# A change to a kernel

A Trainium2 kernel in raw Bass. Each change is traced through the code before it is run; then its result is given, and at the end why.

## The inputs

From the reference program:

~~~python
D_MODEL = 1024
BATCH = 1
SEQ = 512
DEPTH = 1
MEM_LEN = 256
MIX_WIDTH = D_MODEL
GDN_HEADS = 4
GDN_HEAD_DIM = 128
GDN_WIDTH = GDN_HEADS * GDN_HEAD_DIM
CFM_WIDTH = MIX_WIDTH - GDN_WIDTH
GDN_SHORT_CONV = 4
CHUNK = 64
CFM_KERNEL = 31
XATTN_HEADS = 4
XATTN_HEAD_DIM = D_MODEL // XATTN_HEADS
D_FF = 2816
FFN_CONV = 3
EPS = 1e-6
IN_COLS = 4 * GDN_WIDTH + 2 * GDN_HEADS + 2 * CFM_WIDTH
DEPTH_2 = 2
N_A_LAYERS = DEPTH_2 // 2
N_B_LAYERS = DEPTH_2 - N_A_LAYERS
RET_HEADS = 4
RET_QK_DIM = 256
RET_V_DIM = 512
RET_WIDTH = RET_HEADS * RET_V_DIM
RET_QK_WIDTH = RET_HEADS * RET_QK_DIM
RET_CHUNK = 128
ROPE_BASE = 10000.0
SB_HEADS = 8
SB_QK_DIM = 128
SB_V_DIM = 256
SB_QK_WIDTH = SB_HEADS * SB_QK_DIM
SB_WIDTH = SB_HEADS * SB_V_DIM
SB_BLOCK = 128
_drawn_inputs = setup_inputs
def setup_inputs(seed=0):
    out = dict(first_inputs(seed))
    for name, value in second_inputs(seed + 1).items():
        if name != "x":
            out[name + "_2"] = value
    return out
def setup_inputs(seed=0):
    import zlib
    import numpy as np
    out = dict(_drawn_inputs(seed))
    spreads = {}
    factors = {'cfm_ln_b': 3.114,
     'ffn_conv_b': 2.749,
     'ret_norm_post_2': 5.823,
     'kv_norm_2': 6.609,
     'sb_norm_pre_2': 6.175,
     'sb_norm_post_2': 6.991}
    for name, (base, spread) in spreads.items():
        noise = np.random.default_rng([zlib.crc32(name.encode()), seed]).standard_normal(out[name].shape)
        drawn = base * np.exp(spread * noise) if base else spread * noise
        out[name] = __import__('jax').numpy.asarray(drawn.astype(out[name].dtype))
    for name, factor in factors.items():
        out[name] = (out[name] * factor).astype(out[name].dtype)
    return out
~~~

## The kernel

This version passes the check below. Parts that the changes do not touch are left out, as marked.

~~~python
from contextlib import ExitStack
import numpy as np
import concourse.bass as bass
from concourse import mybir
F32 = mybir.dt.float32
F32R = mybir.dt.float32r
ALU = mybir.AluOpType
ACT = mybir.ActivationFunctionType
AXX = mybir.AxisListType.X
T = 512
NB = 4
EPS = 1e-6
# ... lines 13 to 38 left out
    def wait_ge(self, sem, value):
        if self.had.get(sem.name, 0) < value:
            self.had[sem.name] = value
            self.e.wait_ge(sem, value)
class Dry:
    def __init__(self):
        self.n = 0
    def wait_ge(self, *a, **k):
        return self
    def then_inc(self, *a, **k):
        return self
    matmul = transpose = activation = tensor_tensor = tensor_scalar = scalar_tensor_tensor = wait_ge
    tensor_copy = tensor_reduce = reciprocal = bn_stats = bn_aggr = memset = dma_start = wait_ge
# ... lines 52 to 54 left out
        self.both = first, last
# ... lines 56 to 111 left out
def program(nc, A, out):
    root = ExitStack()
    with root:
# ... lines 115 to 133 left out
        RC = alloc(root, "rc", [128, 16])
# ... lines 135 to 149 left out
        with ExitStack() as ph:
# ... lines 151 to 163 left out
            SMV = alloc(ph, "smv", [128, 160])
# ... lines 165 to 225 left out
        ab = SMV[:, 0:32].rearrange("p (b c) -> p b c", c=8)
        def sv(i, n=16):
            return SMV[:, 32 + i * 16:32 + i * 16 + n]
        def sv3(i):
            return sv(i).rearrange("p (b h) -> p b h", h=4)
# ... lines 231 to 260 left out
        def by_head(i, p):
            return sv3(i)[:, :, 2 * p:2 * p + 2].rearrange("p b h -> p h b")
# ... lines 263 to 278 left out
        wabh, wabl, lgt, lgp, dcv, dca = (
            sig(n) for n in ("wab_hi", "wab_lo", "logit_sbuf", "logit_ps", "decay_vec", "decay_act"))
        vtp, vts = sig("v_tok_ps"), sig("v_tok")
        gmm, gdv, gac, ggp = (sig(n) for n in ("gdn_ps", "gdn_vec", "gdn_act", "gdn_pool"))
# ... lines 283 to 293 left out
        signals = [d_prm, d_prs, xsum, d_cst, d_wab, d_mem, d_cm, d_ch, d_cs, d_dd, d_sb, *d_x, *d_h, *d_w, hi, lo, used, xh, xl,
                   x2h, x2l, sq, sa, cs, ms, pw, dg, rw, rb, hs, zero, hvp, yr, cv, cva, wabh, wabl, lgt, lgp, dcv, dca, vtp, vts,
                   gmm, gdv, gac, ggp, memh, meml, memq, mems, glv, gla, tpd, tpa, tpp, kmv, vma, gtv, gta, lnv, lna, lnp,
# ... lines 297 to 346 left out
        def tensor_program(e):
# ... lines 348 to 362 left out
            def beat():
                bg.tick()
                fg.tick()
                side.tick()
# ... lines 367 to 476 left out
            t.then_inc(*lgp("ab"))
# ... lines 478 to 481 left out
            def logits():
# ... lines 483 to 487 left out
                rel[7] = [(dcv, "ab")]
                yield
            def decay():
                yield
                pe.wait_ge(*dcv["g"])
# ... lines 493 to 495 left out
                one(b[:, 16:32], BLK, sv(1), False, True).then_inc(*gmm("cum"))
                rel[6] = [(dcv, "cum")]
                yield
                b = bank(6)
                pe.wait_ge(*dcv["cum"])
                e.transpose(b[0:16, 0:128], sv(3), IDN[:]).then_inc(*gmm("g16"))
                rel[6] = [(dcv, "g16")]
                yield
                for p in range(2):
                    for h in range(2):
                        b = bank(6 + h)
                        pe.wait_ge(*dcv["g16"])
# ... lines 508 to 511 left out
                        t.then_inc(*gmm(("grow", p, h)))
                        rel[6 + h] = [(dcv, ("diff", p, h)), (dca, ("ea", p, h))]
                    yield
                yield
            def chain(p):
# ... lines 517 to 525 left out
                t.then_inc(*gmm((p, "kk")))
# ... lines 527 to 534 left out
                t.then_inc(*gmm((p, "cs")))
# ... lines 536 to 551 left out
                t.then_inc(*gmm((p, "qk")))
# ... lines 553 to 559 left out
                t.then_inc(*gmm((p, "tl")))
                rel[A_] = [(gac, (p, "tl", 0))]
                yield
                for n_ in range(5):
# ... lines 564 to 570 left out
                    t.then_inc(*gmm((p, "lt", n_)))
# ... lines 572 to 580 left out
                    t.then_inc(*gmm((p, "tt", n_)))
                    rel[B_] = [(gdv, (p, "tt", n_ + 1))]
                    if n_ < 4:
# ... lines 584 to 588 left out
                        t.then_inc(*gmm((p, "tx", n_)))
                        rel[A_] = [(gac, (p, "tl", n_ + 1))]
                    yield
                for h in range(2):
# ... lines 593 to 596 left out
                    t.then_inc(*gmm((p, "keys", h)))
                    rel[KBANK[p][h]] = [(gdv, (p, "keys", h))]
                yield
                for h in range(2):
# ... lines 601 to 609 left out
                    t.then_inc(*gmm((p, "u", h)))
                    rel[KBANK[p][h]] = [(gac, (p, "u", h))]
                yield
                for par in range(2):
# ... lines 614 to 621 left out
                    t.then_inc(*gmm((p, "w", par)))
# ... lines 623 to 626 left out
                for n in range(8):
# ... lines 628 to 634 left out
                    t.then_inc(*gmm((p, "ws", n)))
# ... lines 636 to 641 left out
                    if n < 7:
# ... lines 643 to 646 left out
                        t.then_inc(*gmm((p, "kv", n)))
# ... lines 648 to 652 left out
                    t.then_inc(*gmm((p, "o", n)))
# ... lines 654 to 1084 left out
        def scalar_program(e):
# ... lines 1086 to 1088 left out
            def beat(n=1):
                for _ in range(n):
                    bg.tick()
                    fg.tick()
                    side.tick()
                    gp.tick()
            def ahead(n):
                while st["hi"] < min(n, NS):
                    j = st["hi"]
                    ac.wait_ge(*d_w[j % NRAW][j])
                    if j >= NSPL:
                        ac.wait_ge(*used[j - NSPL])
                    e.activation(SH[j % NSPL][:], RAW[j % NRAW][:], ACT.Copy).then_inc(*hi(j))
                    st["hi"] += 1
            def square(key, dst, src, *after):
                for w in after:
                    ac.wait_ge(*w)
                e.activation(dst, src, ACT.Square).then_inc(*sq(key))
            def y_square(b, k, src, *after):
                if k == 0 and b > 1:
                    ac.wait_ge(*rw[("h", b - 1)])
                if k == 3:
                    ac.wait_ge(*sa[("y", b, 1)])
                square(("y", b, k), SQ[(k - 1) % 2][:] if k else SA[:], src, *after)
            def y_half_square(b, k, hf, src, *after):
                if hf:
                    ac.wait_ge(*(sa[("y", b, k)] if k < 7 and b < 5 else cs[("y", b, 0)]))
                else:
                    ac.wait_ge(*sa[("y", b, 3 if k < 6 else 2)])
                square(("y", b, k, hf), half(SQ, k % 4), src, *after)
            def y_rstd(b, hf):
                ac.wait_ge(*zero["eps"])
                ac.wait_ge(*cs[("y", b, hf)])
                if b > 1:
                    ac.wait_ge(*yv[("y", b - 1, "n", 7, 1)])
                e.activation(YR[:, TH[hf]], PS[7][:, TH[hf]], ACT.Ln, scale=1.0 / 1024, bias=EPB[:]).then_inc(
                    *yr((b, hf, "ln")))
                ac.wait_ge(*yr[(b, hf, "ln")])
                e.activation(YR[:, TH[hf]], YR[:, TH[hf]], ACT.Exp, scale=-0.5).then_inc(*yr((b, hf)))
            def h_square(b, k, hf):
                if hf:
                    ac.wait_ge(*(sa if k in H_PAIR[b] else cs)[("h", b, k, 0)])
                ac.wait_ge(*hv[(b, k, hf)])
                square(("h", b, k, hf), hsq(k), H[:, k, TH[hf]])
            def tile_hi(b, k, hf, g, dst, s, key, free):
                ac.wait_ge(*hv[(b, k, hf)])
                ac.wait_ge(*free)
                e.activation(dst[:, k, TH[hf]], H[:, k, TH[hf]], ACT.Copy, scale=prm(g[0], g[1] + k)).then_inc(
                    *s((key, k, hf)))
            ac.wait_ge(*d_prm["prm"])
            e.preload_act_table_set("natural_log_exp_and_others")
            for k in range(8):
                ac.wait_ge(*d_x[k][k])
                e.activation(XH[:, k, :], xt(k), ACT.Copy, scale=prm("norm_g", k)).then_inc(*xh(("x", k)))
                for n in {0: (1,), 1: (2,), 3: (3,), 7: (4,)}.get(k, ()):
                    ahead(n)
                square(("x", k), xsq(k), xt(k))
            ac.wait_ge(*d_wab["wab"])
            e.activation(WABH[:], WAB, ACT.Copy).then_inc(*wabh(0))
            ac.wait_ge(*zero["eps"])
            ac.wait_ge(*cs["x"])
            e.activation(RB[:], PS[7][:], ACT.Ln, scale=1.0 / 1024, bias=EPB[:]).then_inc(*yr(("x", "ln")))
            ac.wait_ge(*yr[("x", "ln")])
            e.activation(RB[:], RB[:], ACT.Exp, scale=-0.5).then_inc(*yr("x"))
            ac.wait_ge(*d_prs["prs"])
            def conv_act(n):
                p, i = n // 6, n % 6
                tile = (i // 2) * 4 + 2 * p + i % 2
                dst = QKS[p][:, i, :] if i < 4 else hd(R2[p], i - 4)
                ac.wait_ge(*cv[(n, 3)])
                if p == 0:
                    ac.wait_ge(*xl[("x", 7)])
                e.activation(dst, CA[n % 2][:], ACT.Silu).then_inc(*cva(tile))
            def decay():
                yield
                ac.wait_ge(*dcv["cum"])
                e.activation(sv(5), sv(3), ACT.Exp).then_inc(*dca("eg"))
                ac.wait_ge(*dcv["rest"])
                e.activation(sv(7), sv(7), ACT.Exp).then_inc(*dca("ekd"))
                yield
# ... lines 1169 to 1175 stand in the diff
                    yield
                relu_exp(1)
                yield
            def relu_exp(p):
                ac.wait_ge(*dcv[("diff", p, 1)])
                e.activation(UA[p], UA[p], ACT.Relu, scale=-1.0).then_inc(*dca(("relu", p)))
                ac.wait_ge(*dca[("relu", p)])
                e.activation(UA[p], UA[p], ACT.Exp, scale=-1.0).then_inc(*dca(("dec", p)))
            def chain(p):
                QK = QKS[p]
                yield
                for h in range(2):
                    ac.wait_ge(*cva[2 * p + h])
                    e.activation(hd(R1[p], h), QK[:, h, :], ACT.Square).then_inc(*gac((p, "sq", h)))
                yield
                for _ in range(4):
                    yield
                ac.wait_ge(*gmm[(p, "tl")])
                e.activation(UT[p], PS[KBANK[p][0]][:], ACT.Copy).then_inc(*gac((p, "tl", 0)))
                yield
                for n_ in range(5):
                    yield
                    if n_ < 4:
                        ac.wait_ge(*gmm[(p, "tx", n_)])
                        e.activation(UT[p], PS[KBANK[p][0]][:], ACT.Copy).then_inc(*gac((p, "tl", n_ + 1)))
                    yield
                yield
                for h in range(2):
                    ac.wait_ge(*gmm[(p, "u", h)])
                    e.activation(hd(R3[p], h), PS[KBANK[p][h]][:], ACT.Copy).then_inc(*gac((p, "u", h)))
                yield
                for par in range(2):
                    ac.wait_ge(*gmm[(p, "w", par)])
                    dst = R1[p].rearrange("p (g q c) -> p g q c", q=2, c=64)[:, :, par, :]
                    e.activation(dst, g3(PS[KBANK[p][par]][:]), ACT.Copy).then_inc(*gac((p, "w", par)))
                yield
                for _ in range(16):
                    yield
                for h in range(2):
                    ac.wait_ge(*gmm[(p, "o", 7)])
                    e.activation(QK[:, h, :], PS[6 + h][:], ACT.Copy).then_inc(*gac((p, "ot", h)))
            def mem():
                for k in range(8):
                    ac.wait_ge(*d_mem["mem"])
                    e.activation(MXH[:, k, :], mt(k), ACT.Copy, scale=prm("mem_g", k)).then_inc(*memh(("m", k)))
                    if k > 2:
                        ac.wait_ge(*mems[k - 2])
                    e.activation(MSQR[k % 2] if k else MSUM[:], mt(k), ACT.Square).then_inc(*memq(k))
                    yield
                for _ in range(3):
                    yield
            tmps = [KQ[:, 2, :], KQ[:, 3, :]]
            def taps_gp(c):
                for j in range(31):
                    w = prm("cw", c * 31 + j)
                    src = CP[:, c, 2 + j:2 + j + T]
                    ac.wait_ge(*glv[(c, "glu")])
                    if j == 0:
                        e.activation(ACC[:, c, :], src, ACT.Identity, scale=w, bias=prm("cb", c)).then_inc(*tpa((c, 0)))
                    else:
                        if j >= 3:
                            ac.wait_ge(*tpp[(c, j - 2)])
                        elif c == ON_GP[1]:
                            ac.wait_ge(*tpp[(ON_GP[0], 28 + j)])
                        if "switch" in gpb:
                            ac.wait_ge(*cva[11])
                        gpb[("tmp", c, j)], gpb["last"] = tmps[j % 2], (c, j)
                        e.activation(tmps[j % 2], src, ACT.Copy, scale=w).then_inc(*tpa((c, j)))
                    yield
            gpb.pop("switch", 0)
            ahead(7)
# ... lines 1247 to 1261 stand in the diff
            beat(3)
            ahead(10)
            bg.add(chain(0))
            def glu(c, j):
                beat(3)
                ahead(j + 5)
                if c == 0:
                    conv_act(4)
                    conv_act(5)
                ac.wait_ge(*glv[(c, "sg")])
                e.activation(VF[:], VF[:], ACT.Sigmoid).then_inc(*gla(c))
                beat(3)
                ahead(j + 6)
                if c in ON_GP:
                    gp.add(taps_gp(c))
            glu(0, 6)
            side.add(mem())
            glu(1, 8)
            for n in range(6, 12):
                beat(3)
                ahead(9 + n)
                conv_act(n)
                if n == 10:
                    fg.add(chain(1))
            gpb["switch"] = gpb["last"]
            tmps[:] = [CA[0][:], CA[1][:]]
            glu(2, 16)
            glu(3, 18)
            def cfm_norm():
                for _ in range(6):
                    yield
                for c in range(4):
                    ac.wait_ge(*lnv[("xc", c)])
                    if c < 2:
                        ac.wait_ge(*onp[(1, "cs")])
                    e.activation(CSQ[c][:], ACC[:, c, :], ACT.Square).then_inc(*lnq(c))
                for _ in range(8):
                    yield
            def cfm_tail(c):
                ac.wait_ge(*lnv[("sc", c)])
                e.activation(ACC[:, c, :], ACC[:, c, :], ACT.Silu, bias=prm("lb", c)).then_inc(*lna(c))
                ac.wait_ge(*lna[c])
                ac.wait_ge(*used[39])
                e.activation(X2H[:, 4 + c, :], ACC[:, c, :], ACT.Copy).then_inc(*x2h(("2mix", 4 + c)))
            def gdn_out(p):
                if p:
                    yield
                if p:
                    ac.wait_ge(*onp[(0, "cs")])
                for h in range(2):
                    ac.wait_ge(*gac[(p, "ot", h)])
                    e.activation(SQ[h][:], QKS[p][:, h, :], ACT.Square).then_inc(*onq((p, h)))
                for _ in range(4):
                    yield
            def head_hi(k):
                ac.wait_ge(*onv[(k // 2, "fin", k % 2)])
                e.activation(X2H[:, k, :], GT[:, k, :], ACT.Copy).then_inc(*x2h(("2mix", k)))
            def mem_v(cg, j):
                for tb in range(2):
                    ac.wait_ge(*used[j + 3 if tb else (j + 3, 0)])
                    ac.wait_ge(*onv[(0, "fin", 1)])
                    ac.wait_ge(*pw["mem"])
                    e.activation(VM[:, tb, cg * 512:cg * 512 + 512], PS[2 * cg + tb][:],
                                 ACT.Copy, scale=LNC[:, 2 + tb:3 + tb]).then_inc(*vma((cg, tb)))
            bg.drain()
            side.drain()
            for i, (kind, n) in enumerate(KEYS_GATES):
                if i == 5:
                    side.add(gdn_out(0))
                if kind == "mk":
                    beat()
                    gp.tick()
                    ahead(25 + i)
                else:
                    beat(3)
                    ahead(25 + i)
                    ac.wait_ge(*gtv[n])
                    e.activation(GT[:, n, :], GT[:, n, :], ACT.Silu).then_inc(*gta(n))
            gp.drain()
            fg.drain()
# ... lines 1342 to 1363 left out
            def y_first(y, b, m, j, bk, src_used=None):
                ac.wait_ge(*used[j])
                if b:
                    y_square(b, m, PS[bk][:])
                e.activation(Y[:, m, :], PS[bk][:], ACT.Copy).then_inc(*ya((y, m)))
# ... lines 1369 to 1411 left out
            def attend(h):
# ... lines 1413 to 1415 left out
                for u in range(2):
# ... lines 1417 to 1419 left out
                    for v in range(2):
                        tb = 2 * u + v
                        e.activation(Pm[:, tb, :], PS[4 + u][:, v * 256:v * 256 + 256], ACT.Exp, scale=1.0 / 16,
# ... lines 1423 to 1520 left out
            for h in range(4):
# ... lines 1522 to 1534 left out
                for tb in range(NB):
# ... lines 1536 to 1538 left out
                    e.activation(VH[:, tb, :], PS[RVB[h][tb]][:], ACT.Copy, scale=RC[:, tb:tb + 1]).then_inc(*rta(("v", h, tb)))
# ... lines 1540 to 1546 left out
                for tb in range(NB):
# ... lines 1548 to 1550 left out
                    e.activation(GR[:, tb, :], PS[tb][:], ACT.Silu, scale=RC[:, tb:tb + 1]).then_inc(*rta(("g", h, tb)))
# ... lines 1552 to 1572 left out
            def weights(p, h):
# ... lines 1574 to 1598 left out
                e.activation(F, F, ACT.Exp, scale=-1.0).then_inc(*sta(("exp", p, h)))
# ... lines 1600 to 1607 left out
                for s in range(NB):
                    n, o = (4 - s) * 128, SOFF[s]
                    ac.wait_ge(*stv[("c", p, h, s)])
                    e.activation(ZHS[h][:, o:o + n], ZZ[:, o:o + n], ACT.Exp)
                    e.activation(ZZ[:, o:o + n], ZZ[:, o:o + n], ACT.Exp).then_inc(*sta(("w", p, h, s)))
# ... lines 1613 to 1641 left out
            for p in range(4):
# ... lines 1643 to 1651 left out
                        beat(2)
                        ahead(j + i + 5)
                    while flow["z"] < 2 * p:
                        bg.tick()
                bg.drain()
                for part in (weights, values):
                    for h in range(2):
                        bg.add(part(p, h))
                j += 4
                if p:
                    flow["hold"] = True
                    sout(p - 1)
                    flow["hold"] = False
                    j += 4
                for part in ("gv" if p == 3 else "vg"):
                    for i in range(4):
                        if part == "g" or i < 3:
                            beat(2)
                            ahead(j + i + 5)
                        if part == "g":
                            ac.wait_ge(*stv[("g", p, i)])
                            e.activation(GS[:, i, :], GS[:, i, :], ACT.Silu).then_inc(*sta(("g", p, i)))
                            flow["g"].add((p, i))
                    if part == "v":
                        for tb in range(NB):
                            ac.wait_ge(*used[j + 3 if tb == 3 else (j + 3, tb)])
                            if p:
                                ac.wait_ge(*stm[("o", p - 1, 1, 1)])
                            e.activation(VH[:, tb, :], PS[SVB[p][tb]][:], ACT.Copy,
                                         scale=RC[:, tb:tb + 1]).then_inc(*sta(("v", p, tb)))
                            if tb % 2:
                                beat()
                        ahead(j + (8 if p == 3 else 9))
                        flow["v"].add(p)
                    j += 4
            while len(bg.todo) > 1:
                bg.tick()
            sout(3)
            boundary(5, j, 0, [], 2)
        def vector_program(e):
            ve = Lane(e)
            bg, fg, side, tp = Side(), Side(), Side(), Side()
            st = {"lo": 0}
            def beat(n=1, taps=1):
                for _ in range(n):
                    bg.tick()
                    fg.tick()
                    side.tick()
                    tp.ticks(taps)
            def low(n):
                while st["lo"] < min(n, NS):
                    j = st["lo"]
                    ve.wait_ge(*hi[j])
                    e.tensor_tensor(SL[j % NSPL][:], RAW[j % NRAW][:], SH[j % NSPL][:].bitcast(F32),
                                    ALU.subtract).then_inc(*lo(j))
                    st["lo"] += 1
            def diag(dst, n, col):
                return e.tensor_tensor(dst.rearrange("p (a b) -> p a b", b=128), bm(IDN[:], n), bc(col, 128), ALU.mult)
            def mean_sq(key, n=NB):
                ve.wait_ge(*cs[(*key, h_heads(key[1])[-1], 1)])
                e.tensor_scalar(MSQ[:, 0:n], PS[4][:, 0:n], 1.0 / 1024, EPS, ALU.mult, ALU.add).then_inc(*ms(key))
            def rstd_diag(key):
                ve.wait_ge(*pw[key])
                diag(DG[:], NB, RC[:, 0:NB]).then_inc(*dg(key))
            def row_copy(key):
                ve.wait_ge(*rw[key])
                e.tensor_copy(RB[:], PS[HRB[key[1]]][:]).then_inc(*rb(key))
            ve.wait_ge(*d_prm["prm"])
            for k in range(8):
                ve.wait_ge(*xh[("x", k)])
                e.scalar_tensor_tensor(XL[:, k, :], xt(k), prm("norm_g", k), XH[:, k, :].bitcast(F32), ALU.mult,
                                       ALU.subtract).then_inc(*xl(("x", k)))
                if k:
                    ve.wait_ge(*sq[("x", k)])
                    if k > 1:
                        ve.wait_ge(*xsum[k - 1])
                    e.tensor_tensor(xsq(0), xsq(0), xsq(k), ALU.add).then_inc(*xsum(k))
                for n in {0: (1,), 1: (2,), 3: (3,), 7: (4,)}.get(k, ()):
                    low(n)
            ve.wait_ge(*wabh[0])
# ... lines 1732 to 1738 stand in the diff
                ve.wait_ge(*used[j])
                ve.wait_ge(*yr["x"])
                ve.wait_ge(*(cv[(n - 1, 3)] if n else zero["pad"]))
                e.tensor_tensor(PAD[:, 4:4 + T], PS[bk][:], RB[:], ALU.mult).then_inc(*cv((n, 0)))
                ve.wait_ge(*cv[(n, 0)])
                if n >= 2:
                    q, i2 = (n - 2) // 6, (n - 2) % 6
                    ve.wait_ge(*cva[(i2 // 2) * 4 + 2 * q + i2 % 2])
# ... lines 1747 to 1752 stand in the diff
            def decay():
                yield
                ve.wait_ge(*gmm["cum"])
                e.tensor_copy(SMV[:, 80:112], PS[6][:, 0:32]).then_inc(*dcv("cum"))
                ve.wait_ge(*dcv["cum"])
                e.tensor_tensor(sv(7), sv(4), sv(3), ALU.subtract).then_inc(*dcv("rest"))
                yield
                ve.wait_ge(*gmm["g16"])
                e.tensor_copy(G16, PS[6][0:16, 0:128]).then_inc(*dcv("g16"))
                yield
# ... lines 1763 to 1768 stand in the diff
                            t = e.tensor_tensor(g3(UA[p][R, h * 256:h * 256 + 256]),
                                                b[R, :].rearrange("p (b q c) -> p b q c", q=2, c=64)[:, :, par, :],
                                                bc(sv3(3)[:, :, 2 * p + h][R], 64), ALU.subtract)
                            if par:
                                t.then_inc(*dcv(("diff", p, h)))
                    yield
                yield
            def chain(p):
                QK = QKS[p]
                A_, B_ = (PS[i] for i in KBANK[p])
                yield
                ve.wait_ge(*gmm[(p, "kk")])
                ve.wait_ge(*d_ch["ch"])
                KD = hd(R3[p], 0)
                e.tensor_tensor(g3(KD), g3(B_[:]), bm(csh["id64"], 8), ALU.mult).then_inc(*gdv((p, "kd")))
                ve.wait_ge(*gdv[(p, "kd")])
                e.tensor_reduce(smp(p, MSQK), g3(KD), AXX, ALU.add).then_inc(*gdv((p, "kn")))
                ve.wait_ge(*gdv[(p, "kn")])
                e.tensor_scalar(smp(p, MSQK), smp(p, MSQK), 1.0, EPS, ALU.mult, ALU.add).then_inc(*gdv((p, "msk")))
                yield
                yield
                ve.wait_ge(*gmm[(p, "cs")])
                e.tensor_scalar(smp(p, MSQK + 1), A_[:, 0:8], 1.0, EPS, ALU.mult, ALU.add).then_inc(*gdv((p, "msq")))
# ... lines 1792 to 1798 stand in the diff
                e.tensor_tensor(hb(smp(p, FK)), hb(smp(p, FJ)), by_head(7, p), ALU.mult).then_inc(*gdv((p, "fk")))
                yield
                for h in range(2):
                    ve.wait_ge(*vtp[(p, h)])
                    ve.wait_ge(*ggp[(p, "nk")])
                    e.tensor_tensor(h3(R1[p], h), A_[:].rearrange("p (b c) -> p b c", c=128),
                                    bc(smp(p, NK)[:, 4 * h:4 * h + 4], 128), ALU.mult).then_inc(*vts((p, h)))
                    if h == 0:
                        yield
                ve.wait_ge(*gmm[(p, "kk")])
                ve.wait_ge(*ggp[(p, "ul")])
                e.tensor_tensor(UL[p], UL[p], B_[:], ALU.mult).then_inc(*gdv((p, "lt")))
                ve.wait_ge(*d_ch["ch"])
                ve.wait_ge(*gdv[(p, "lt")])
                e.scalar_tensor_tensor(g3(UTT[p]), g3(UL[p]), -1.0, bm(csh["m1t"], 8), ALU.mult, ALU.mult).then_inc(
                    *gdv((p, "tta")))
                ve.wait_ge(*gdv[(p, "tta")])
                e.tensor_tensor(g3(UTT[p]), g3(UTT[p]), bm(csh["id64"], 8), ALU.add).then_inc(*gdv((p, "tt", 0)))
                yield
                ve.wait_ge(*gmm[(p, "qk")])
                e.tensor_tensor(UA[p], UA[p], B_[:], ALU.mult).then_inc(*gdv((p, "at")))
                ve.wait_ge(*ggp[(p, "rq")])
                e.tensor_tensor(smp(p, C2), smp(p, RQK + 1), smp(p, RQK + 1), ALU.mult).then_inc(*gdv((p, "c2")))
                yield
                for n_ in range(5):
                    ve.wait_ge(*gmm[(p, "lt", n_)])
                    e.scalar_tensor_tensor(g3(UX[p]), g3(A_[:]), -1.0, bm(csh["id64"], 8), ALU.mult, ALU.add).then_inc(
                        *gdv((p, "xx", n_)))
                    if n_ < 2:
                        h = n_
                        ve.wait_ge(*dca[("ea", p, h)])
                        e.tensor_tensor(QK[:, h, :], QK[:, h, :], hd(R4[p], h), ALU.mult).then_inc(*gdv((p, "qe", h)))
                        e.tensor_copy(EG[p][:, h, :], hd(R4[p], h)[:, 63:T:64]).then_inc(*gdv((p, "eg", h)))
                    yield
                    ve.wait_ge(*gmm[(p, "tx" if n_ < 4 else "tt", n_)])
                    e.tensor_copy(UTT[p], B_[:]).then_inc(*gdv((p, "tt", n_ + 1)))
                    yield
                for h in range(2):
                    ve.wait_ge(*gmm[(p, "keys", h)])
                    ve.wait_ge(*gdv[(p, "fk")])
                    ve.wait_ge(*gdv[(p, "eg", 1)])
                    ve.wait_ge(*dca["eg"])
                    b3 = (A_, B_)[h][:].rearrange("p (b c) -> p b c", c=128)
                    e.tensor_tensor(h3(R2[p], h), b3, bc(sv3(5)[:, :, 2 * p + h], 128), ALU.mult)
                    e.tensor_tensor(h3(R4[p], h), b3, bc(smp(p, FK)[:, 4 * h:4 * h + 4], 128), ALU.mult).then_inc(
                        *gdv((p, "keys", h)))
                yield
                yield
                yield
                VN = QK[:, 2:4, :].rearrange("p h (b c) -> p h b c", c=128)
                U4 = v4(R3[p])
                for n in range(8):
                    tb, R = n // 2, RR[n % 2]
                    ve.wait_ge(*gac[(p, "u", 1)])
                    ve.wait_ge(*gmm[(p, "ws", n)])
                    e.tensor_tensor(VN[R, :, tb, :], U4[R, :, tb, :],
                                    A_[R, 0:256].rearrange("p (h c) -> p h c", h=2), ALU.subtract).then_inc(
                        *gdv((p, "vn", n)))
                    yield
                    if n < 7:
                        ve.wait_ge(*gmm[(p, "kv", n)])
                        ve.wait_ge(*(gdv[(p, "s", n - 1)] if n else ggp[(p, "s0")]))
                        for h in range(2):
                            t = e.scalar_tensor_tensor(SS[:, h, :], SS[:, h, :], EG[p][:, h, n:n + 1],
                                                       B_[:, h * 128:h * 128 + 128], ALU.mult, ALU.add)
                            if h:
                                t.then_inc(*gdv((p, "s", n)))
                    yield
            def mem():
                for k in range(8):
                    ve.wait_ge(*memh[("m", k)])
                    e.scalar_tensor_tensor(MXL[:, k, :], mt(k), prm("mem_g", k), MXH[:, k, :].bitcast(F32), ALU.mult,
                                           ALU.subtract).then_inc(*meml(("m", k)))
                    yield
                yield
                ve.wait_ge(*cs["m"])
                e.tensor_scalar(LNC[:, 0:2], PS[3][:, 0:2], 1.0 / 1024, EPS, ALU.mult, ALU.add).then_inc(*ms("mem"))
                yield
                ve.wait_ge(*pw["mem"])
                diag(DG[:, 0:256], 2, LNC[:, 2:4]).then_inc(*dg("mem"))
                yield
                ve.wait_ge(*rw["mem"])
                ve.wait_ge(*dcv["cum"])
                e.tensor_copy(MRB, PS[3][:, 0:256]).then_inc(*rb("mem"))
                yield
            def taps(c):
                for q in range(31):
                    w = prm("cw", c * 31 + q)
                    src = CP[:, c, 2 + q:2 + q + T]
                    if q == 0:
                        ve.wait_ge(*glv[(c, "glu")])
                        ve.wait_ge(*zero["cp"])
                        ve.wait_ge(*xl[("x", 7)])
                        e.tensor_scalar(ACC[:, c, :], src, w, prm("cb", c), ALU.mult, ALU.add).then_inc(*tpd((c, q)))
                    else:
                        ve.wait_ge(*tpd[(c, q - 1)])
                        e.scalar_tensor_tensor(ACC[:, c, :], src, w, ACC[:, c, :], ALU.mult, ALU.add).then_inc(
                            *tpd((c, q)))
                    yield
            conv(0, 0, 0)
            low(5)
            conv(1, 1, 1)
            ve.wait_ge(*lgp["ab"])
            e.tensor_tensor(ABT, PS[4][0:8, :], RB[0:8, :], ALU.mult).then_inc(*lgt(0))
            low(6)
            conv(2, 2, 2)
            low(7)
            ve.wait_ge(*lgp["tok"])
            e.tensor_copy(SMV[:, 0:32], PS[7][:, 0:32]).then_inc(*dcv("ab"))
            ve.wait_ge(*dcv["ab"])
            av = ab[:, :, 0:4]
            e.tensor_tensor(av, av, bm(PRM[:, PCOL["dtb"]:PCOL["dtb"] + 4], 4), ALU.add).then_inc(*dcv("ab1"))
            conv(3, 3, 3)
            ve.wait_ge(*dca["ln"])
            ve.wait_ge(*dcv["ab1"])
            e.scalar_tensor_tensor(sv3(1), av, 0.0, sv3(0), ALU.max, ALU.add).then_inc(*dcv("soft"))
# ... lines 1915 to 1925 stand in the diff
            def glu(c, j):
                beat(3)
                ve.wait_ge(*used[j])
                ve.wait_ge(*lgp["tok"])
                if c:
                    ve.wait_ge(*glv[(c - 1, "glu")])
                e.tensor_tensor(VF[:], PS[GLB[c][0]][:], RB[:], ALU.mult).then_inc(*glv((c, "sg")))
                low(j + 4)
                beat(3)
                cp = CP[:, c, 32:32 + T]
                ve.wait_ge(*used[j + 1])
                if c == 3:
                    ve.wait_ge(*mems[7])
                e.tensor_tensor(cp, PS[GLB[c][1]][:], RB[:], ALU.mult).then_inc(*glv((c, "cp")))
                ve.wait_ge(*glv[(c, "cp")])
                ve.wait_ge(*gla[c])
                e.tensor_tensor(cp, cp, VF[:], ALU.mult).then_inc(*glv((c, "glu")))
                low(j + 5)
                if c not in ON_GP:
                    tp.add(taps(c))
            glu(0, 6)
            side.add(mem())
            glu(1, 8)
            for n in range(6, 12):
                beat(3)
                conv(n, 4 + n, n % 2)
                low(8 + n)
                if n == 10:
                    fg.add(chain(1))
            glu(2, 16)
            glu(3, 18)
            def cfm_norm():
                yield
                ve.wait_ge(*tpp[(0, 30)])
                ve.wait_ge(*tpd[(1, 30)])
                ve.wait_ge(*tpd[(3, 30)])
                e.tensor_tensor(CT, ACC[:, 0, :], ACC[:, 1, :], ALU.add).then_inc(*lnv(("acc", 1)))
                ve.wait_ge(*lnv[("acc", 1)])
                e.tensor_tensor(CT, CT, ACC[:, 3, :], ALU.add).then_inc(*lnv(("acc", 3)))
                yield
                ve.wait_ge(*tpp[(2, 30)])
                ve.wait_ge(*lnv[("acc", 3)])
                e.tensor_tensor(CT, CT, ACC[:, 2, :], ALU.add).then_inc(*lnv("acc"))
                for _ in range(3):
                    yield
                ve.wait_ge(*lnp["mean"])
                e.tensor_scalar(LNC[:, 4:8], PS[4][:, 0:NB], 1.0 / 512, None, ALU.mult).then_inc(*lnv("mean"))
                ve.wait_ge(*lnv["mean"])
                diag(CDG, NB, LNC[:, 4:8]).then_inc(*lnv("mdiag"))
                yield
                for c in range(4):
                    ve.wait_ge(*lnp["mrow"])
                    e.tensor_tensor(ACC[:, c, :], ACC[:, c, :], PS[5][:], ALU.subtract).then_inc(*lnv(("xc", c)))
                yield
                ve.wait_ge(*lnq[0])
                for c in range(1, 4):
                    ve.wait_ge(*lnq[c])
                    if c > 1:
                        ve.wait_ge(*lnv[("sq", c - 1)])
                    e.tensor_tensor(CSQ[0][:], CSQ[0][:], CSQ[c][:], ALU.add).then_inc(*lnv(("sq", c)))
                for _ in range(4):
                    yield
                ve.wait_ge(*lnp["var"])
                e.tensor_scalar(LNC[:, 4:8], PS[4][:, 0:NB], 1.0 / 512, EPS, ALU.mult, ALU.add).then_inc(*lnv("var"))
                yield
                yield
                ve.wait_ge(*pw["ln"])
                diag(CDG, NB, LNC[:, 8:12]).then_inc(*lnv("vdiag"))
                yield
                for c in range(4):
                    ve.wait_ge(*lnp["vrow"])
                    e.scalar_tensor_tensor(ACC[:, c, :], ACC[:, c, :], prm("lg", c), PS[5][:], ALU.mult,
                                           ALU.mult).then_inc(*lnv(("sc", c)))
                yield
            def gdn_out(p):
                if p:
                    yield
                QK = QKS[p]
                ve.wait_ge(*onp[(p, "cs")])
                ve.wait_ge(*gdv[(p, "c2")])
# ... lines 2006 to 2034 left out
            for i, (kind, n) in enumerate(KEYS_GATES):
                if i == 5:
                    side.add(gdn_out(0))
                if kind == "mk":
# ... lines 2039 to 2041 left out
                    if n == 0:
                        ve.wait_ge(*gmm[(0, "w", 1)])
# ... lines 2044 to 2141 left out
            def attend(h):
# ... lines 2143 to 2156 left out
                e.reciprocal(SX[:, 12:16], SX[:, 8:12]).then_inc(*axv(("r", h)))
# ... lines 2158 to 2226 left out
            def y_add(key, m, j, bk, before):
                ve.wait_ge(*used[j])
                ve.wait_ge(*before)
                e.tensor_tensor(Y[:, m, :], Y[:, m, :], PS[bk][:], ALU.add).then_inc(*yv(key))
# ... lines 2231 to 2537 left out
        def pool_program(e):
            po = Lane(e)
            bg, fg, side, gp = Side(), Side(), Side(), Side()
            def beat(n=1):
                for _ in range(n):
                    bg.tick()
                    fg.tick()
                    side.tick()
                    gp.tick()
# ... lines 2547 to 2575 left out
            def decay():
                for _ in range(4):
                    yield
                for p in range(2):
                    po.wait_ge(*dca[("dec", p)])
# ... lines 2581 to 2583 left out
            def chain(p):
# ... lines 2585 to 2601 left out
                for n_, s in enumerate(LEVELS):
                    po.wait_ge(*(gmm[(p, "lt", n_ - 2)] if n_ >= 2 else gdv[(p, "lt")]))
# ... lines 2604 to 2612 left out
                if p:
                    po.wait_ge(*gdv[(0, "s", 6)])
                    po.wait_ge(*gmm[(0, "o", 7)])
# ... lines 2616 to 2783 left out
def constants():
# ... lines 2785 to 2801 left out
    for h in range(4):
        lg = np.log1p(-np.exp2(-5.0 - h))
        diff = np.arange(T)[None, :] - p
        rd.append(np.where(diff >= 0, np.exp(lg * np.maximum(diff, 0)), 0.0) / 16.0)
# ... lines 2806 to 2820 left out
    I = {k: np.asarray(v) for k, v in inputs.items()}
# ... lines 2822 to 2864 left out
~~~

## The check

Each version is built for the chip and then run in the instruction-level simulator with its race detector on. The run must end, and the outputs must be finite and agree with the reference within bounds. A version can fail by a data race, a semaphore race, a deadlock, NaN or inf, wrong values, a read of memory that it has not written, or a refusal by the build. The simulator fills memory that was never written with NaN and refuses most reads of bytes that still belong to an earlier tile. The race detector takes semaphore waits and drains, with what follows from them, as order. Queue order serves between TensorE's matmuls and transposes, except in the row-tile case below; on another engine it does not order a compute instruction's write after an earlier compute instruction's read, whatever the distance. It also counts as data races, when nothing orders them, two engines on one PSUM bank and 32-partition quadrant, reads included; two matmuls from different row tiles of one tiling mode into one bank and quadrant; and two Pool instructions in which different Q7 cores both read or both write the same 16 partitions, the cores being counted from each operand's start partition. A wait on an engine's compute instruction covers its earlier compute instructions. Most reads of SBUF or PSUM bytes last written under another tensor's name are refused, padding included.

## Change 1, to the kernel above

~~~diff
--- before.py
+++ after.py
@@ -1169,7 +1169,7 @@
                 yield
                 for p in range(2):
                     for h in range(2):
-                        ac.wait_ge(*dcv[("diff", p, h)])
+                        ac.wait_ge(*gmm[("grow", p, h)])
                         e.activation(hd(R4[p], h), PS[6 + h][:], ACT.Exp).then_inc(*dca(("ea", p, h)))
                     if p:
                         relu_exp(0)
@@ -1247,15 +1247,15 @@
             ahead(8)
             for n in range(3):
                 conv_act(n)
-            ac.wait_ge(*dcv["ab1"])
-            e.activation(sv3(2), ab[:, :, 4:8], ACT.Sigmoid).then_inc(*dca("beta"))
             e.preload_act_table_set("natural_log_exp_and_others")
             e.activation(LNC[:, 12:16], PRM[:, PCOL["alog"]:PCOL["alog"] + 4], ACT.Exp).then_inc(*dca("ea"))
+            ac.wait_ge(*dcv["ab1"])
             e.activation(sv3(0), ab[:, :, 0:4], ACT.Abs).then_inc(*dca("abs"))
             ac.wait_ge(*dca["abs"])
             e.activation(sv(0), sv(0), ACT.Exp, scale=-1.0).then_inc(*dca("exp"))
             ac.wait_ge(*dca["exp"])
             e.activation(sv(0), sv(0), ACT.Ln, bias=1.0).then_inc(*dca("ln"))
+            e.activation(sv3(2), ab[:, :, 4:8], ACT.Exp, scale=-1.0).then_inc(*dca("beta"))
             conv_act(3)
             ahead(9)
             side.add(decay())
@@ -1732,7 +1732,7 @@
             e.tensor_tensor(WABL[:], WAB, WABH[:].bitcast(F32), ALU.subtract).then_inc(*wabl(0))
             ve.wait_ge(*d_cst["one"])
             ve.wait_ge(*d_prs["prs"])
-            def conv(n, j, bk):
+            def conv(n, j, bk, mid=0):
                 p, i = n // 6, n % 6
                 tile = (i // 2) * 4 + 2 * p + i % 2
                 C = CA[n % 2]
@@ -1747,6 +1747,8 @@
                 e.tensor_scalar(C[:], PAD[:, 1:1 + T], prm("gconv", tile * 4), None, ALU.mult).then_inc(
                     *cv((n, "t", 0)))
                 for q in (1, 2, 3):
+                    if q == 2:
+                        beat(mid)
                     ve.wait_ge(*cv[(n, "t", q - 1)])
                     e.scalar_tensor_tensor(C[:], PAD[:, 1 + q:1 + q + T], prm("gconv", tile * 4 + q), C[:], ALU.mult,
                                            ALU.add).then_inc(*cv((n, "t", q) if q < 3 else (n, 3)))
@@ -1763,6 +1765,7 @@
                 for p in range(2):
                     for h in range(2):
                         ve.wait_ge(*gmm[("grow", p, h)])
+                        ve.wait_ge(*dca[("ea", p, h)])
                         b = PS[6 + h]
                         for par in range(2):
                             R = RR[par]
@@ -1792,7 +1795,7 @@
                 ve.wait_ge(*ggp[(p, "rk")])
                 e.tensor_tensor(smp(p, FJ), smp(p, RQK), smp(p, RQK), ALU.mult).then_inc(*gdv((p, "rk2")))
                 ve.wait_ge(*gdv[(p, "rk2")])
-                ve.wait_ge(*dca["beta"])
+                ve.wait_ge(*dcv["beta"])
                 e.tensor_tensor(hb(smp(p, FJ)), hb(smp(p, FJ)), by_head(2, p), ALU.mult).then_inc(*gdv((p, "fj")))
                 ve.wait_ge(*gdv[(p, "fj")])
                 ve.wait_ge(*dca["ekd"])
@@ -1915,11 +1918,14 @@
             ve.wait_ge(*dcv["soft"])
             ve.wait_ge(*dca["ea"])
             e.scalar_tensor_tensor(sv3(1), sv3(1), -1.0, bm(LNC[:, 12:16], 4), ALU.mult, ALU.mult).then_inc(*dcv("g"))
+            ve.wait_ge(*dca["beta"])
+            e.tensor_scalar(sv3(2), sv3(2), 1.0, 1.0, ALU.mult, ALU.add).then_inc(*dcv("beta1"))
+            ve.wait_ge(*dcv["beta1"])
+            e.reciprocal(sv3(2), sv3(2)).then_inc(*dcv("beta"))
             low(8)
             side.add(decay())
             beat(2)
-            conv(4, 4, 5)
-            beat()
+            conv(4, 4, 5, mid=1)
             conv(5, 5, 0)
             low(9)
             bg.add(chain(0))
~~~

### Trace

1. The diff in order.
 - ACT `decay`: the wait before Exp of `PS[6 + h]` into `hd(R4[p], h)` changes from `dcv[("diff", p, h)]` to `gmm[("grow", p, h)]`.
 - ACT main: the Sigmoid into `sv3(2)` (SMV 64:80) goes. `dca("beta")` now follows `dca("ln")` and marks Exp(-b). The `ab1` wait moves below the LNC[12:16] Exp.
 - DVE `conv`: new `mid`, giving `beat(mid)` at q == 2.
 - DVE `decay`: an added wait on `dca[("ea", p, h)]` before the two subtracts.
 - DVE `chain`: `dca["beta"]` becomes `dcv["beta"]`.
 - DVE main: an in-place add of 1 and a reciprocal on `sv3(2)`, with new signals `beta1` and `beta`. `conv(4, 4, 5)` plus `beat()` becomes `conv(4, 4, 5, mid=1)`.

2. Banks 6 and 7. Can ACT and DVE now read one bank together? For p=0, h=0, PE increments `grow`, ACT reads bank 6 and increments `ea`, and DVE waits for `ea` before both subtracts. The sharing is serial in the reverse of the old order. While ACT reads bank 7 for h=1, DVE may read bank 6, a different bank. For p=1, PE takes bank 6 again under `rel[6 + h] = [(dcv, ("diff", p, h)), (dca, ("ea", p, h))]`, which names both readers. The Trainium skill's PSUM page makes overlapping engine accesses to one bank and quadrant an error, reads included; none is left here.

3. Does ACT lose cover for its R4 write? Old cover was DVE through diff(p,h). New cover runs through `grow`, which PE issues after `pe.wait_ge(*dcv["g16"])`, so DVE work through g16 is ordered. DVE work after g16 and before diff(0,h) is the tail of conv 4, conv 5 and `low(9)`: PAD, CA, RB, PRM, PS, RAW/SH/SL. At p=1 the window also holds the start of chain(0), with R3[0] and small columns. None is R4 by name; the allocation lines are left out. The R4 readers, `("qe", h)` and `("eg", h)`, stand behind a wait for `dca[("ea", p, h)]`.

4. UA: does Relu still follow the subtract? `relu_exp(p)` waits `dcv[("diff", p, 1)]`, and DVE instructions before it are covered, so h=0 too. At p=1 ACT issues ea(1,0) and ea(1,1), then relu_exp(0) on diff(0,1). Closed.

5. Does reversing ea and diff make a cycle? ACT ticks: `beat(3)` takes the decay generator to its first yield, then eg/ekd, then the yield at 1169. `ahead(10)` follows, then glu(0)'s three beats give ea(0,*), ea(1,*) with relu_exp(0), and relu_exp(1). DVE ticks: `beat(2)` gives the empty step and cum/rest, the mid beat gives g16, and glu(0)'s three beats give diff(0,*), diff(1,*) and the end.
 - ea(0,h) needs grow(0,h), which needs g16, done inside conv 4. diff(0,h) then needs ea(0,h).
 - grow(1,h) needs diff(0,h) and ea(0,h), both behind it. ea(1,h) needs grow(1,h), and diff(1,h) needs ea(1,h).
 - ACT's earlier work at that tick is chain(0)'s squares, which wait on `cva[0]` and `cva[1]`, already produced by conv_act(0) and (1). conv_act(4), which needs cv(4,3), comes only after these beats.
 - `ahead(10)` may wait for `used[9 - NSPL]`. PE needed ea(0,h) for grow(1,h) in the old order as well, so that edge is not new. Low parts through 8 are issued before DVE reaches diff(0,0), since `low(9)` precedes glu(0).
 No cycle appears in the printed lines.

6. The mid beat. At that point bg, fg and tp are empty on DVE; only decay is in side. It runs after q=1 of conv 4 and waits `gmm["g16"]`, whose PE transpose needs `dcv["cum"]`, made in the second beat. Does PE first need the end of conv 4? Bank 5 was read by `cv((4, 0))`, issued before the mid beat; cv(4,3) is consumed by ACT, later. Could G16 lie over PAD, still read by q=2 and q=3? In the old order conv 5 overwrote PAD right after g16 while PE had yet to read G16 in grow, so such a placement would have been faulty already. CA[0] held conv 4's result for ACT, so it is ruled out the same way. The total of beats before glu(0) is 3 in both versions, so later phases keep their ticks. Other conv calls use `beat(0)`, an empty loop.

7. The gate arithmetic. ACT gives exp(-b), DVE gives x*1.0+1.0, then 1/x: sigmoid(b), finite for ordinary logits. Writes and reads of SMV 64:80: the ACT Exp increments `dca("beta")`; DVE waits, adds and increments `beta1`; it waits, takes the reciprocal and increments `beta`; chain waits `dcv["beta"]` before `by_head(2, p)`. The Trainium skill's VectorE page warns that same-engine read-after-write needs a semaphore; both links have one. The operands are fp32 SBUF with immediates, legal on DVE.

8. Does the ACT block read early? The LNC Exp reads PRM, covered by `d_prs`, and writes columns 12:16, which have no printed earlier user, so it needs no `ab1`. Abs reads ab[0:4] after `ab1`. The new Exp reads ab[4:8], copied under `dcv("ab")`, which the `ab1` wait includes. No printed DVE line rewrites those columns. The Exp stands under the preloaded natural-log/exp set, before conv_act(3)'s Silu.

9. Does the DVE beta wait hang? ACT reaches it after conv_act(0..2) and `ab1`, and DVE issues conv(2) and `ab1` before waiting for `ln`. The Exp sits right behind `ln` and before conv_act(3). Of the `dcv` and `dca` signals, PE's `cum` waits only for `dcv["g"]`. Closed.

10. Semaphores. `dca` increments come only from ACT and `dcv` only from DVE in the printed lines; both are in queue order, and keys map to counts by program. Moving `beta` behind `ln` shifts counts alike for every waiter. `("ea")` and `("ea", p, h)` are distinct keys. The mid beat interleaves `dcv` with `cv`, separate semaphores.

11. Another reader of `sv3(2)`? Pool's chain (2585 to 2601) is left out. The printed reader is the DVE FJ product, which was moved to the new signal. A hidden reader still on `dca["beta"]` would race; no printed line shows one.

12. Weighing: no certain fault is met. The riskiest new access is ACT's earlier Exp from banks 6 and 7 into R4, closed for PSUM by `ve.wait_ge(*dca[("ea", p, h)])` and for R4 by the grow wait behind `dcv["g16"]`. What remains is a hidden alias or a hidden beta reader. The forecast is a pass.

Verdict before the run: it passes the check (chance of passing: 86 in 100).

### Result

The version passed the check.

## Why change 1 passed

A near version failed with a data race:

~~~text
PsumBankConflict: PSUM bank conflict (core 0): DVE READ(ps6) and the earlier Activation READ(ps6) both use PSUM bank 6, partitions 0-31, and nothing orders them: the earlier instruction is Activation instruction #41 and engine DVE is only synchronized with Activation instructions through #37.
Prior Instruction I-10177 : ACT Activation wait:S[gdn_ps]>=3 out=[dt.float32@u_x3_set:[[1024, 128], [1, 512]]] in=[dt.float32@ps6_set:[[512, 128], [1, 512]], 0, 1, 0] func=ActivationFunctionType.Exp  update:S[decay_act]++1
[cut]
~~~

From that version to this one:

~~~diff
--- before.py
+++ after.py
@@ -1766,4 +1766,5 @@
                     for h in range(2):
                         ve.wait_ge(*gmm[("grow", p, h)])
+                        ve.wait_ge(*dca[("ea", p, h)])
                         b = PS[6 + h]
                         for par in range(2):
~~~

The easiest place to break was PSUM banks 6 and 7 in `decay`. In the old order ACT's Exp of `PS[6 + h]` waited `dcv[("diff", p, h)]`, so it read after DVE's subtracts. The change makes ACT wait only `gmm[("grow", p, h)]`, the same signal DVE waits for, so that order is gone. The added `ve.wait_ge(*dca[("ea", p, h)])` puts DVE's two subtracts behind ACT's Exp.

The near version lacks just that line. Its message names DVE READ(ps6) against Activation #41, an Exp from `ps6_set` that waits `gdn_ps` >= 3. By the printed increments `cum`, `g16`, `("grow", 0, 0)` that is the Exp for p=0, h=0. DVE was synchronized with Activation only through #37.

The deciding rule is in the check's own text and the message: two engines on one bank and quadrant count, reads included. The Trainium skill's PSUM page agrees, with ScalarE and VectorE reads colliding on trn2.

The reversed order makes no cycle: grow(1,h) needs diff(0,h) and ea(0,h), both behind it, as `rel[6 + h]` lists both readers. The new sigmoid is also ordered, through `dca["beta"]`, `dcv["beta1"]` and `dcv["beta"]`.

The trace in hindsight. The forecast was right. Step 2 decided it, by finding that DVE waits for `ea` before both subtracts; the near run confirms that this wait is what separates the reads. Steps 3 and 6 rested on left-out allocations (R4, G16, PAD) and argued partly from the old order; step 5 left `ahead(10)` and its `used` edge to unseen lines; step 11 could not see Pool's chain. The pass settles these for the simulator: no race on R4 or G16, no deadlock, and no Pool reader of `sv3(2)` left unordered. The chip run of this version is not run.

To carry over. When a wait that made one engine read a PSUM bank after another is replaced by a wait on the producer, check that the other reader gains a wait on the first, since two reads of one bank and quadrant also conflict, and then that the reversed order closes no cycle.
